# A change to a kernel

A Trainium2 kernel in raw Bass. Each change is traced through the code before it is run; then its result is given, and at the end why.

## The inputs

From the reference program:

~~~python
D_MODEL = 1024
BATCH = 1
SEQ = 512
DEPTH = 1
N_META = 16
GLA_H = 4
GLA_DK = D_MODEL // 2 // GLA_H
GLA_DV = D_MODEL // GLA_H
GLA_LR = 16
GLA_TAU = 16.0
GLA_CHUNK = 64
DSA_H = 16
DSA_DH = D_MODEL // DSA_H
DSA_Q_LORA = D_MODEL // 4
DSA_KV_LAT = D_MODEL // 8
IDX_H = 8
IDX_D = 64
TOPK_MAX = 256
QBLK = 128
ML_H = 4
ML_DK = D_MODEL // 2 // ML_H
ML_DV = D_MODEL // ML_H
ML_CONV = 4
ML_CHUNK = 64
T5_BUCKETS = 32
T5_MAX_DIST = 128
D_FF = 4 * D_MODEL
EPS = 1e-6
NEG = -1e30
COL_SPLITS = (
    GLA_H * GLA_DK, GLA_H * GLA_DK, GLA_H * GLA_DV, GLA_H * GLA_DV, GLA_LR,
    DSA_Q_LORA, DSA_KV_LAT, IDX_D, IDX_H,
    ML_H * ML_DK, ML_H * ML_DK, ML_H * ML_DV, ML_H * ML_DV, ML_H, ML_H,
    D_MODEL, D_MODEL, D_MODEL,
)
N_COLS = sum(COL_SPLITS)
kernel_name = "hybrid_gla_dsa_mlstm_trunk"
~~~

The reference program's inputs, by name, type and shape:

~~~text
x: float32 [1, 512, 1024]
meta_tokens: float32 [16, 1024]
t5_bias: float32 [32, 16]
g_pre_mix: float32 [1, 1024]
w_in: float32 [1, 1024, 9696]
b_in: float32 [1, 9696]
w_gla_a2: float32 [1, 16, 512]
b_gla_a: float32 [1, 512]
g_gla_head: float32 [1, 256]
w_br_gla: float32 [1, 1024, 1024]
g_dsa_q: float32 [1, 256]
w_dsa_uq: float32 [1, 256, 2048]
w_idx_q: float32 [1, 256, 512]
g_dsa_kv: float32 [1, 128]
w_dsa_uv: float32 [1, 16, 128, 64]
idx_ln_g: float32 [1, 64]
idx_ln_b: float32 [1, 64]
w_br_dsa: float32 [1, 1024, 1024]
ml_conv: float32 [1, 4, 1024]
ml_f_bias: float32 [1, 4]
g_ml_head: float32 [1, 256]
w_br_ml: float32 [1, 1024, 1024]
w_out: float32 [1, 1024, 1024]
g_post_mix: float32 [1, 1024]
g_pre_mlp: float32 [1, 1024]
w_up: float32 [1, 1024, 4096]
w_down: float32 [1, 4096, 1024]
g_post_mlp: float32 [1, 1024]
~~~

## The kernel

This version passes the check below. Parts that the changes do not touch are left out, as marked.

~~~python
import concourse.bass as bass
from concourse import mybir
from contextlib import ExitStack
FP32 = mybir.dt.float32
F32R = mybir.dt.float32r
BF16 = mybir.dt.bfloat16
U32 = mybir.dt.uint32
ACT = mybir.ActivationFunctionType
ALU = mybir.AluOpType
D = 1024
SEQ = 512
META = 16
ALL = META + SEQ
HALF = ALL // 2
P = 128
KT = D // P
QT = SEQ // P
HEADS = 4
DK = D // 2 // HEADS
DV = D // HEADS
# ... lines 21 to 23 left out
FF = 4 * D
# ... lines 25 to 29 left out
BIG = 1e30
# ... lines 31 to 94 left out
def plan():
# ... lines 96 to 133 left out
    for m in range(2):
        feature(f"gb{m}", "w_in", C_GATE + D + m * P)
# ... lines 136 to 143 left out
    def gate(name):
        m = int(name[2:])
        feature(name, "w_in", (C_MO if name[:2] == "mo" else C_GATE + D) + m * P)
# ... lines 147 to 173 left out
    for h in range(HEADS):
# ... lines 175 to 179 left out
        if h + 1 < HEADS:
            all_values(f"gv{h + 1}", C_GV + (h + 1) * DV)
# ... lines 182 to 187 left out
    for h in range(HEADS):
# ... lines 189 to 191 left out
        else:
            gates("tc", C_GATE + 2 * D, 0, 2)
        if h + 1 < HEADS:
            all_values(f"mv{h + 1}", C_MV + (h + 1) * DV)
    gates("tc", C_GATE + 2 * D, 2, 8)
# ... lines 197 to 228 left out
def build(nc, a, line, scratch, rows, out):
    chunks, real, tl = plan()
    ctx = ExitStack()
    with ctx:
# ... lines 233 to 236 left out
        def region(offset, specs):
            with ExitStack() as r:
                if offset:
                    r.enter_context(nc.sbuf_tensor(f"below_{specs[0][0]}", [P, offset // 4], FP32))
                return [r.enter_context(nc.sbuf_tensor(n, sh, dt)) for n, sh, dt in specs]
# ... lines 242 to 246 left out
        ones = sb("ones", [P, P])
# ... lines 248 to 259 left out
        YO = MIXO + KT * SEQ * 4
# ... lines 261 to 263 left out
        xh, xl, mix = region(XO, [("xh", [P, KT, ALL], F32R), ("xl", [P, KT, ALL], F32R), ("mix", [P, KT, SEQ], FP32)])
        rline, oh, t5 = region(MIXO, [("rline", [DSA_H, LPITCH], FP32), ("oh", [BUCKETS, LINE], FP32),
                                      ("t5", [BUCKETS, DSA_H], FP32)])
        (table, L, PT, PTm, kvT, kvn, kvm, keep, low, psm, prec, q4, qlat, S, top8, rl, wi, stage) = region(YO, [
# ... lines 268 to 272 left out
        hold = nc.dram_tensor("hold", (KT, P, SEQ), FP32).ap()
        (table4,) = region(YO, [("table4", [P, 2, ALL], FP32)])
        QO = KVO + (ALL + QT * P + P) * 4 + QT * ALL * 2 + 3 * 72 * 4 + 2 * P * 4
        SO = QO + DSA_H * SEQ * 4
        (uvw,) = region(SO, [("uvw", [P, DSA_H, 64], FP32)])
        kn, hsel, qmask, wtail, qtail = region(LO, [
            ("kn", [P, ALL], FP32), ("hsel", [IDX_H, P], FP32), ("qmask", [P, META], FP32), ("wtail", [P, META], FP32),
            ("qtail", [P, IDX_H // 2 * META], FP32)])
        cq, sq = region(QO + 4 * SEQ * 4, [("cq", [P, 2, SEQ], FP32), ("sq", [P, 2, SEQ], FP32)])
        cqh, cql = region(PTO, [("cqh", [P, 2, SEQ], F32R), ("cql", [P, 2, SEQ], F32R)])
        (qi,) = region(QO, [("qi", [P, 4, SEQ], FP32)])
        rk, ckv, ki, sqk = region(SO, [("rk", [P, ALL], FP32), ("ckv", [P, ALL], FP32), ("ki", [P, ALL], FP32),
                                       ("sqk", [P, ALL], FP32)])
        rq, xc = region(SO + QT * ALL * 4 + 64, [("rq", [P, SEQ], FP32), ("xc", [P, ALL], FP32)])
        X, Xm, grow, junk, brow, ss = region(QO, [
            ("X", [P, QT, D], FP32), ("Xm", [META, D], FP32), ("grow", [P, D], FP32), ("junk", [P, D], FP32),
            ("brow", [NROW, P], FP32), ("ss", [P, QT + 1], FP32)])
        mixh, mixl = region(XO, [("mixh", [P, KT, SEQ], F32R), ("mixl", [P, KT, SEQ], F32R)])
        yh, yl = region(YO, [("yh", [P, KT, SEQ], F32R), ("yl", [P, KT, SEQ], F32R)])
        AO = YO + 2 * KT * SEQ * 4
        (sgate, gtmp, vb, qh, ATm, kh, vh, vm, AT, sqo, rso, on, km) = region(AO, [
            ("sgate", [P, 2, SEQ], FP32), ("gtmp", [P, 2, SEQ], FP32), ("vb", [P, D], FP32),
            ("qh", [P, 2, SEQ], FP32), ("ATm", [P, SEQ], FP32), ("kh", [P, 2, ALL], FP32), ("vh", [P, 2, QT, DV], FP32),
            ("vm", [P, 2, DV], FP32), ("AT", [P, QT, SEQ], FP32),
            ("sqo", [P, 2, SEQ], FP32), ("rso", [P, SEQ], FP32), ("on", [P, 2, SEQ], FP32), ("km", [P, 2, P], FP32)])
        BO = AO + (2 * SEQ * 2 + D + 2 * SEQ + 2 * ALL + 2 * QT * DV + 2 * DV + QT * SEQ + SEQ + 2 * SEQ + SEQ + 2 * SEQ + 2 * P) * 4
        (a2, G, E, QL, KL, QQ, KHt, gt, gf, gch) = region(BO, [
            ("a2", [P, HEADS * DK], FP32),
            ("G", [P, 2, ALL], FP32), ("E", [P, SEQ], FP32), ("QL", [P, 2, SEQ // 2], FP32), ("KL", [P, 2, SEQ], FP32),
            ("QQ", [P, SEQ], FP32), ("KHt", [P, ALL - P], FP32), ("gt", [P, QT + 1], FP32), ("gf", [P, QT + 1], FP32),
            ("gch", [P, ALL], FP32)])
        (zc, cv, sgc, lf_, bcum_, M_, uT, uTt, fbias_, um_, Mb, Md, Wd, Mt, Wt, ATt, later_t) = region(BO, [
            ("zc", [P, ALL + 3], FP32), ("cv", [P, ALL], FP32), ("sgc", [P, ALL], FP32), ("lf", [P, ALL], FP32),
            ("bcum", [64 + HEADS, ALL], FP32), ("M", [64 + HEADS, ALL], FP32),
            ("uT", [P, QT, HEADS], FP32), ("uTt", [2 * META, HEADS], FP32),
# ... lines 308 to 314 stand in the diff
        GR = slice(64, 64 + HEADS)
        um = um_[GR, :]
        u, lf, bcum, M, fbias = small[GR, :], lf_[GR, :], bcum_[GR, :], M_[GR, :], fbias_[GR, :]
        NO = XO + 2 * KT * SEQ * 4
        nh, nl = region(NO, [("nh", [P, KT, SEQ], F32R), ("nl", [P, KT, SEQ], F32R)])
        UO = NO + 2 * KT * SEQ * 4
        (U,) = region(UO, [("U", [P, FT, SEQ], FP32)])
        xn, dg = region(UO, [("xn", [P, QT, D], FP32), ("dg", [P, QT, P], FP32)])
        uh, ul, rrow = region(XO, [("uh", [P, 4, SEQ], F32R), ("ul", [P, 4, SEQ], F32R), ("rrow", [P, SEQ], FP32)])
        gains, jk, ssf, hres = region(UO + FT * SEQ * 4, [
            ("gains", [P, 2, D], FP32), ("jk", [P, SEQ], FP32), ("ssf", [P, 3, QT, 2], FP32),
            ("hres", [P, QT, D], FP32)])
        def gate_store(m):
            return [vh[:, 0, 0:2, :].rearrange("p a b -> p (a b)"), vh[:, 0, 2:4, :].rearrange("p a b -> p (a b)"),
                    kh[:, 0, 0:SEQ], qh[:, 0, :], vb[:, 0:SEQ], vb[:, SEQ:D], AT[:, 0, :], AT[:, 1, :]][m]
        def Ls(v):
            return L[:, v % 6, :] if v % 6 < 4 else rl[:, v % 6 - 4, :]
        GP = [ctx.enter_context(nc.psum_tensor(f"GP{i}", [P, 1024], FP32)) for i in range(2)]
        PA = [ctx.enter_context(nc.psum_tensor(f"PA{i}", [P, 1024], FP32)) for i in range(2)]
        def bank(i):
            return PA[i // 2][:, (i % 2) * SEQ:(i % 2 + 1) * SEQ]
        def halves(ps, n=P):
            return ps[0:n, :].rearrange("p (a b) -> p a b", a=2)[:, :, 0:HALF]
        def two(t, n=P):
            return t[0:n, 0:ALL].rearrange("p (a b) -> p a b", a=2)
        def accumulators(name, hf, t):
            pair = GP if hf else PA
            return pair[t // 2][:, (t % 2) * SEQ:(t % 2 + 1) * SEQ]
        def cc(name, k=0, n=P):
            return col[0:n, ROWS[name] + k:ROWS[name] + k + 1]
        raw_in = [sem(f"raw_in{i}") for i in range(NRAW)]
        hi_done, split_done, gemm_done = sem("hi_done"), sem("split_done"), sem("gemm_done")
        gfree = [sem(f"gfree{i}") for i in range(2)]
        act_c, dve_c, pool_c = sem("act_chain"), sem("dve_chain"), sem("pool_chain")
        row_zero, ld_rows, ld_line = sem("row_zero"), sem("ld_rows"), sem("ld_line")
# ... lines 350 to 359 left out
        hold_out, ld_mo, mo_sig = sem("hold_out"), sem("ld_mo"), sem("mo_sig")
# ... lines 361 to 370 left out
        km_ok, sum_sq, av_ps, av_sq, av_ss, av_rs, on_ok = sem("km_ok"), sem("sum_sq"), sem("av_ps"), sem("av_sq"), sem("av_ss"), sem("av_rs"), sem("on_ok")
# ... lines 372 to 399 left out
        def _(sp):
# ... lines 401 to 403 left out
            for c in real:
# ... lines 405 to 445 left out
                if c["src"] == "w_down" and c["c0"] == 0 and c["k0"] == 0:
                    sp.wait_ge(h_ok, 2 * QT)
                    sp.dma_start(gains[:, 0, :], a["g_post_mlp"].broadcast_to([P, D])).then_inc(ld_g, 16)
# ... lines 449 to 455 left out
        def _(pool):
            nc.gpsimd.memset(grow[:, 0:3 * D // 4], 0.0).then_inc(grow_zero, 1)
# ... lines 458 to 463 left out
            nc.gpsimd.affine_select(out=later_neg[:, :], in_=later_neg[:, :], compare_op=ALU.is_ge, fill=-BIG, base=META,
                                    pattern=[[-1, META + P]], channel_multiplier=1).then_inc(pool_c, 1)
            nc.gpsimd.affine_select(out=later_bigT[:, :], in_=later_bigT[:, :], compare_op=ALU.is_ge, fill=BIG, base=0,
# ... lines 467 to 484 left out
            for c in real:
# ... lines 486 to 492 left out
                for at in range(0, n, PIECE):
                    to = min(at + PIECE, n)
                    part = nc.gpsimd.tensor_tensor(lo[:, at:to], src[:, at:to], hi[:, at:to].bitcast(FP32), ALU.subtract)
                part.then_inc(split_done, 1)
        @block.scalar
        def _(act):
            n = [0]
            def seq(ins):
                n[0] += 1
                ins.then_inc(act_c, 1)
                act.wait_ge(act_c, n[0])
            def lnexp():
                nc.scalar.preload_act_table_set("natural_log_exp_and_others")
            def inv_root(t, src, width, wait=False, add=True):
                seq(nc.scalar.activation(t, src, ACT.Ln, bias=eps[0:t.shape[0], :] if add else 0.0, scale=1.0 / width))
# ... lines 508 to 520 left out
            def input_norm(t):
# ... lines 522 to 524 left out
                seq(nc.scalar.activation(junk[0:n_, :], src, ACT.Square, accum_out=ss[0:n_, t:t + 1]))
                inv_root(ss[0:n_, t:t + 1], ss[0:n_, t:t + 1], D, wait=True).then_inc(rs_ok, 1)
            def input_high(t):
# ... lines 528 to 534 left out
                for hf in range(2):
                    act.wait_ge(xt_ps, 2 * t + hf + 1)
                    nc.scalar.activation(xh[:, 4 * hf:4 * hf + 4, META + t * P:META + (t + 1) * P],
                                         bank(2 * (t % 2) + hf).rearrange("p (f n) -> p f n", n=P), ACT.Copy).then_inc(xh_ok, 1)
# ... lines 539 to 576 left out
            def hold_in(m):
                if m:
                    act.wait_ge(hold_out, 16 * m)
                nc.scalar.activation(stage[:, :], ready(f"mo{m}")[:, 0:SEQ], ACT.Identity, bias=cc("mo", m)).then_inc(gfree[tl[f"mo{m}"].slot], 1)
            def hold_away(m):
                whole(f"mo{m}")
                act.dma_start(hold[m], stage[:, :]).then_inc(hold_out, 16)
# ... lines 584 to 664 left out
            for m in range(KT):
                act.wait_ge(uv_ps, m + 1)
                nc.scalar.activation(yh[:, m, :], bank(m % 4), ACT.Copy).then_inc(yh_b, 1)
# ... lines 668 to 674 left out
            act.dma_start(vb[:, :], a["b_in"][0:1, C_GV:C_GV + D].broadcast_to([P, D])).then_inc(ld_a, 16)
# ... lines 676 to 678 left out
            def gate_of(h):
# ... lines 680 to 685 left out
                seq(nc.scalar.activation(gch[:, :], gch[:, :], ACT.Exp, scale=-1.0))
# ... lines 687 to 692 left out
            def off(h):
# ... lines 694 to 698 left out
                seq(nc.scalar.activation(gt[:, :], g0[:, META - 1::P], ACT.Copy, scale=1.0 / 16.0))
# ... lines 700 to 703 left out
            def off_out(h):
                act.wait_ge(od_ps, 3 * h + 1)
                nc.scalar.activation(keysT, bank(0).rearrange("p (t n) -> p t n", t=QT), ACT.Copy).then_inc(od_ev, 1)
            def head_square(k, src):
                nc.scalar.activation(sqo[:, :, :], src, ACT.Square).then_inc(av_sq, 1)
            def head_norm(k):
                act.wait_ge(av_ss, k + 1)
                inv_root(rso[:, :], bank(2), DV).then_inc(av_rs, 1)
            def raw(h, v):
# ... lines 713 to 716 left out
                nc.scalar.activation(gtmp[:, v, :], ps[:, 0:SEQ], ACT.Identity, bias=cc("gr", m)).then_inc(gfree[tl[f"gr{m}"].slot], 1)
            def sigmoids(h):
                for v in range(2):
# ... lines 720 to 722 left out
                    nc.scalar.activation(sgate[:, v, :], gtmp[:, v, :], ACT.Sigmoid).then_inc(sg_ok, 1)
# ... lines 724 to 783 left out
            seq(nc.scalar.activation(lf, lf, ACT.Exp, scale=-1.0))
# ... lines 785 to 790 left out
            act.dma_start(vb[:, :], a["b_in"][0:1, C_MV:C_MV + D].broadcast_to([P, D])).then_inc(ld_v, 16)
# ... lines 792 to 832 left out
            def fetch_gates(h):
                act.wait_ge(y_ok, 8 + 2 * h)
                act.wait_ge(hold_out, 16 * KT)
# ... lines 836 to 844 left out
            def head_squares(h):
                act.wait_ge(av_ps, HEADS + h + 1)
                nc.scalar.activation(sqo[:, :, :], PA[0][:, :].rearrange("p (a b) -> p a b", a=2), ACT.Square).then_inc(av_sq, 1)
                act.wait_ge(dn_ok, h + 1)
                nc.scalar.activation(gtmp[:, 1, :], gtmp[:, 0, :], ACT.Square, scale=(2 * EPS) ** 0.5).then_inc(dn_sq, 1)
            def head_root(h):
                act.wait_ge(av_ss, HEADS + h + 1)
                inv_root(rso[:, :], bank(2), DV, add=False).then_inc(av_rs, 1)
# ... lines 853 to 894 left out
            for n_, g_ in enumerate(["g_post_mix", "g_pre_mlp"]):
                act.dma_start(gains[:, n_, :], a[g_].broadcast_to([P, D])).then_inc(ld_g, 16)
# ... lines 897 to 899 left out
            def first_half(k, t, src):
                seq(nc.scalar.activation(jk[:, :], src, ACT.Square, accum_out=ssf[:, k, t, 0:1]))
                return nc.scalar.activation(ssf[:, k, t, 0:1], ssf[:, k, t, 0:1], ACT.Identity, bias=eps[:, :], scale=1.0 / D)
            def root(k, t, src):
                seq(nc.scalar.activation(jk[:, :], src, ACT.Square, accum_out=ssf[:, k, t, 1:2]))
                seq(nc.scalar.activation(ssf[:, k, t, 0:1], ssf[:, k, t, 1:2], ACT.Ln, bias=ssf[:, k, t, 0:1], scale=1.0 / D))
# ... lines 906 to 918 left out
            def residual(t):
                act.wait_ge(h_ok, 2 * t + 1)
                seq(first_half(1, t, hres[:, t, 0:SEQ]))
# ... lines 922 to 924 left out
                seq(root(1, t, hres[:, t, SEQ:D]))
# ... lines 926 to 952 left out
            for t in range(QT):
# ... lines 954 to 956 left out
                seq(nc.scalar.activation(ssf[:, 2, t, 0:1], ssf[:, 2, t, 1:2], ACT.Ln, bias=ssf[:, 2, t, 0:1], scale=1.0 / D))
                nc.scalar.activation(ssf[:, 2, t, 0:1], ssf[:, 2, t, 0:1], ACT.Exp, scale=-0.5).then_inc(o_ss, 1)
        @block.vector
        def _(dve):
            n = [0]
            def seq(ins):
                n[0] += 1
                ins.then_inc(dve_c, 1)
                dve.wait_ge(dve_c, n[0])
# ... lines 966 to 974 left out
            tt, ts, stt = nc.vector.tensor_tensor, nc.vector.tensor_scalar, nc.vector.scalar_tensor_tensor
            nc.vector.memset(brow[:, :], 0.0).then_inc(row_zero, 1)
            nc.vector.memset(ones[:, :], 1.0).then_inc(ones_ok, 1)
            nc.vector.memset(grow[:, 3 * D // 4:D], 0.0).then_inc(grow_zero, 1)
# ... lines 979 to 983 left out
            def input_scaled(t):
                dve.wait_ge(rs_ok, t + 1)
                dve.wait_ge(ld_x[t], 16)
                if t == QT:
                    stt(Xm[:, :], Xm[:, :], ss[0:META, QT:QT + 1], GP[1][0:META, :], ALU.mult, ALU.mult).then_inc(xn_ok, 1)
                elif t == 0:
                    for c in (slice(0, SEQ), slice(SEQ, D)):
                        dve.wait_ge(gain_ps, 1 + c.start // SEQ)
                        ins = stt(X[:, t, c], X[:, t, c], ss[:, t:t + 1], GP[1][:, c], ALU.mult, ALU.mult)
                    ins.then_inc(xn_ok, 1)
                else:
                    stt(X[:, t, :], X[:, t, :], ss[:, t:t + 1], GP[1][:, :], ALU.mult, ALU.mult).then_inc(xn_ok, 1)
            def input_low(t):
                if t == QT:
                    dve.wait_ge(xh_ok, KT + 1)
                    tt(xl[:, :, 0:META], PA[1][:, 0:KT * META].rearrange("p (k m) -> p k m", m=META),
                       xh[:, :, 0:META].bitcast(FP32), ALU.subtract).then_inc(xl_ok, 1)
# ... lines 1001 to 1003 left out
                for hf in range(2):
                    dve.wait_ge(xh_ok, 2 * t + hf + 1)
                    c = slice(META + t * P, META + (t + 1) * P)
                    tt(xl[:, 4 * hf:4 * hf + 4, c], bank(2 * (t % 2) + hf).rearrange("p (f n) -> p f n", n=P),
                       xh[:, 4 * hf:4 * hf + 4, c].bitcast(FP32), ALU.subtract).then_inc(xl_ok, 1)
# ... lines 1009 to 1022 left out
            for k in range(2):
                seq(stt(cq[:, k, :], cq[:, k, :], cc("dq", k), rq[:, :], ALU.mult, ALU.mult))
            seq(nc.vector.tensor_copy(cqh[:, :, :], cq[:, :, :]))
            tt(cql[:, :, :], cq[:, :, :], cqh[:, :, :].bitcast(FP32), ALU.subtract).then_inc(cqs_ok, 1)
            dve.wait_ge(ssq_ps, 2)
            whole("ik")
            stt(two(xc), halves(PA[0]), -1.0 / P, two(ki), ALU.mult, ALU.add).then_inc(xc_ok, 1)
            dve.wait_ge(rk_ok, 1)
            dve.wait_ge(xc_ok, 1)
            seq(stt(kn[:, :], xc[:, :], cc("ig"), rk[:, :], ALU.mult, ALU.mult))
            ts(kn[:, :], kn[:, :], cc("ib"), None, ALU.add).then_inc(kn_ok, 1)
            dve.wait_ge(rk_ok, 2)
            stt(kvT[:, :], ckv[:, :], cc("dkv"), rk[:, :], ALU.mult, ALU.mult).then_inc(kvT_ok, 1)
# ... lines 1036 to 1038 left out
            nc.vector.tensor_reduce(out=qmask[:, :], in_=ident[:, :].rearrange("p (m q) -> p q m", q=META),
                                    axis=mybir.AxisListType.X, op=ALU.add).then_inc(tail_sel, 1)
            dve.wait_ge(kvn_ok, 3)
            dve.wait_ge(tail_sel, 2)
            stt(wtail[:, :], PA[0][:, WTO:WTO + META], IDX_H ** -0.5, qmask[:, :], ALU.mult, ALU.mult).then_inc(wtail_ok, 1)
            def topk(i, rounds):
# ... lines 1045 to 1047 left out
                for r in rounds:
                    if r == 0:
                        seq(tt(S[0:n_, i - 1, own], S[0:n_, i - 1, own], later_neg[0:n_, META:META + n_], ALU.add))
                    if r < TOPK // 8:
                        seq(nc.vector.max(top8[0:n_, :], sc))
                        seq(nc.vector.match_replace(sc, top8[0:n_, :], sc, MARK))
                    if r == TOPK // 8:
                        seq(ts(keep[0:n_, i - 1, 0:w], sc, MARK / 2, BIG, ALU.is_gt, ALU.mult))
# ... lines 1056 to 1058 left out
            for v in range(SCORES):
# ... lines 1060 to 1064 left out
                else:
                    dve.wait_ge(sc_acc, v)
                    stt(S[0:n_, i - 1, 0:w], rl[0:n_, v % 2, 0:w], wi[0:n_, i - 1, h:h + 1], S[0:n_, i - 1, 0:w],
                        ALU.mult, ALU.add).then_inc(sc_acc, 1)
# ... lines 1069 to 1079 left out
            def logits(v):
# ... lines 1081 to 1084 left out
                if i < QT:
                    r, w = TILE_ROWS[i], TILE_KEYS[i]
                    lg, bias = bank(v % 2)[0:r, 0:w], table[0:r, h, BIAS_AT[i]:BIAS_AT[i] + w]
# ... lines 1088 to 1091 left out
                nc.vector.tensor_tensor_reduce(out=Ls(v)[0:r, 0:w], in0=lg, in1=bias, scale=1.0, scalar=3e38, op0=ALU.add,
# ... lines 1093 to 1097 left out
            def normalised(g):
                i = g // NHEADS2
                r, w = TILE_ROWS[i] if i < QT else P, TILE_KEYS[i]
                dve.wait_ge(p_exp, 2 * g + 2)
                seq(nc.vector.reciprocal(prec[0:r, 2 * g:2 * g + 2], psm[0:r, 2 * g:2 * g + 2]))
                for v in (2 * g, 2 * g + 1):
                    ts(Ls(v)[0:r, 0:w], Ls(v)[0:r, 0:w], prec[0:r, v:v + 1], None, ALU.mult).then_inc(p_nrm, 1)
            for v in range(4):
                logits(v)
            inverted(0)
            for g in range(GROUPS):
                i = g // NHEADS2
                for n_, (tile_, r) in enumerate(rest[ranked_after(g):ranked_after(g + 1)]):
                    topk(tile_, [r])
                    if n_ == 0 and g + 1 < NORM_A:
                        inverted(g + 1)
                if i >= 2:
                    dve.wait_ge(pt_ps, g + 1)
                    dve.wait_ge(pv_ps, g - 1)
                    n_ = min(i, QT - 1) - 1
                    nc.vector.tensor_copy(PT[:, g % 2, 2:2 + n_, :],
                                          PA[1][:, SEQ:SEQ + n_ * 2 * P].rearrange("p (j n) -> p j n", j=n_)).then_inc(pt_d, 1)
                if NORM_A <= g + 1 < GROUPS:
                    normalised(g + 1)
                if g + 2 < GROUPS:
                    logits(2 * g + 4)
                    logits(2 * g + 5)
            for m in range(KT):
                dve.wait_ge(yh_b, m + 1)
                tt(yl[:, m, :], bank(m % 4), yh[:, m, :].bitcast(FP32), ALU.subtract).then_inc(yl_b, 1)
            nc.vector.memset(a2[:, :], 0.0).then_inc(a2_zero, 1)
            for m in range(KT):
                dve.wait_ge(gb_sig, m + 1)
                tt(mix[:, m, :], mix[:, m, :], ready(f"yb{m}")[:, 0:SEQ], ALU.mult).then_inc(gfree[tl[f"yb{m}"].slot], 1)
            nc.vector.memset(vm[:, :, :], 0.0)
# ... lines 1133 to 1138 stand in the diff
            dve.wait_ge(ld_a, 48)
            def values(name, h, part):
                if part < 2:
                    t = tl[f"{name}{h}{'AB'[part]}"]
                    ps = ready(f"{name}{h}{'AB'[part]}")
                    tt(vh[:, h % 2, 2 * part:2 * part + 2, :], ps[:, 0:2 * DV].rearrange("p (t n) -> p t n", t=2),
                       vb[:, h * DV:(h + 1) * DV].unsqueeze(1).broadcast_to([P, 2, DV]), ALU.add).then_inc(gfree[t.slot], 1)
                    return
                ps = ready(f"{name}{h}M")
                dve.wait_ge(f16_ok, 2)
                stt(vm[0:2 * META, h % 2, :], vb[0:2 * META, h * DV:(h + 1) * DV], first16[:, :], ps[0:2 * META, 0:DV], ALU.mult, ALU.add).then_inc(gfree[tl[f"{name}{h}M"].slot], 1)
            def q_in(h):
                ts(qg[:, h % 2, :, 0:P], ready(f"gq{h}")[:, 0:SEQ].rearrange("p (t n) -> p t n", t=QT), cc("gq", h), DK ** -0.5, ALU.add, ALU.mult).then_inc(gfree[tl[f"gq{h}"].slot], 1)
            def k_in(h):
                ts(two(kh[:, h % 2, :]), halves(ready(f"gk{h}")), cc("gk", h), None, ALU.add).then_inc(gfree[tl[f"gk{h}"].slot], 1)
            def forget(h):
                ps = ready(f"gg{h}")
                g0 = G[:, h % 2, :]
                dve.wait_ge(gg_l, h + 1)
                ts(two(g0), halves(ps), cc("a2", h), 0.0, ALU.add, ALU.min).then_inc(gfree[tl[f"gg{h}"].slot], 1)
            def forget_sums(h):
                g0 = G[:, h % 2, :]
                whole(f"gg{h}")
                seq(tt(gch[:, :], g0, gch[:, :], ALU.subtract))
                nc.vector.tensor_tensor_scan(g0[:, 0:META], ones[:, 0:META], gch[:, 0:META], 0.0, ALU.mult, ALU.add)
                for i in range(QT):
                    s0 = slice(META + i * P, META + (i + 1) * P)
                    ins = nc.vector.tensor_tensor_scan(g0[:, s0], ones[:, :], gch[:, s0], 0.0, ALU.mult, ALU.add)
                ins.then_inc(G_ok, 1)
            def parts(t, B):
                v = t.rearrange("p (n two b) -> p n two b", two=2, b=B)
                return v[:, :, 0, :], v[:, :, 1, :]
            def lv_write(h, l):
                B = LEVELS[l]
# ... lines 1173 to 1179 left out
                ins = tt(E[:, 0:SEQ // 2].rearrange("p (n b) -> p n b", b=B), up, mid, ALU.subtract)
# ... lines 1181 to 1183 left out
                tt(E[:, SEQ // 2:SEQ].rearrange("p (n b) -> p n b", b=B), mid, lo_, ALU.subtract).then_inc(lv_w, 1)
# ... lines 1185 to 1202 left out
            def lv_select(h, l):
# ... lines 1204 to 1209 left out
                if l < len(LEVELS) - 1:
                    B = LEVELS[l]
                    n_ = P - B
                    o_ = AT[0:n_, :, 0:P].rearrange("p t (n two b) -> p t n two b", two=2, b=B)[:, :, :, 1, :]
                    m_ = lm[0:n_, l, :].rearrange("p (n b) -> p n b", b=B).unsqueeze(1).broadcast_to([n_, QT, 64 // B, B])
                    d_ = bank(k % 4)[0:n_, 0:QT * 64].rearrange("p (t n b) -> p t n b", t=QT, b=B)
                    nc.vector.copy_predicated(o_, m_.bitcast(U32), d_).then_inc(lv_sel, 1)
                else:
                    single = l < len(LEVELS)
                    m_ = lm[:, l, :] if single else ident[:, :]
                    n_ = P // 2 if single else P
                    for hf in range(2):
                        o_ = AT[:, 2 * hf:2 * hf + 2, 1:P:2] if single else AT[:, 2 * hf:2 * hf + 2, 0:P]
                        d_ = bank(2 + hf)[:, 0:3 * P].rearrange("p (t n) -> p t n", t=2)
                        d_ = d_[:, :, P:P + n_] if single else d_[:, :, 0:P]
                        ins = nc.vector.copy_predicated(o_, m_.unsqueeze(1).broadcast_to([P, 2, n_]).bitcast(U32), d_)
                        if hf == 0:
                            seq(ins)
                    ins.then_inc(lv_sel, 1)
            def off(h):
                dve.wait_ge(od_e, 6 * h + 6)
                tt(KHt[:, :], KHt[:, :], kh[:, h % 2, 0:ALL - P], ALU.mult).then_inc(od_q, 1)
                dve.wait_ge(od_q, 6 * h + 1)
                twice(km[:, h % 2, 0:2 * META], KHt[:, 0:META], km_ok)
                qq = QQ[:, :].rearrange("p (t n) -> p t n", t=QT)
                tt(qq, qq, qg[:, h % 2, :, 0:P], ALU.mult).then_inc(od_q, 1)
                if h + 1 < HEADS:
                    values("gv", h + 1, 0)
                    forget_sums(h + 1)
                if h:
                    low_parts(0, h - 1)
                dve.wait_ge(od_ps, 3 * h + 2)
                nc.vector.tensor_copy(states[:, 0, :], bank(1)[:, 0:DV]).then_inc(od_q, 1)
                for j in range(QT - 1):
                    if j == 1:
                        dve.wait_ge(od_ps, 3 * h + 3)
# ... lines 1246 to 1254 stand in the diff
                    stt(on[:, v, :], src(v), cc(gname, v), rso[:, :], ALU.mult, ALU.mult).then_inc(on_ok, 1)
            def silus(h):
                for v in range(2):
                    m = 2 * h + v
                    dve.wait_ge(sg_ok, m + 1)
                    tt(sgate[:, v, :], gtmp[:, v, :], sgate[:, v, :], ALU.mult).then_inc(silu_ok, 1)
            def branch_out(base, h):
                dve.wait_ge(on_ok, base + 2 * h + 2)
                for v in range(2):
                    if base:
                        dve.wait_ge(mo_sig, 2 * h + v + 1)
                    else:
                        dve.wait_ge(silu_ok, 2 * h + v + 1)
                    tt(on[:, v, :], on[:, v, :], sgate[:, v, :], ALU.mult).then_inc(y_ok, 1)
            def low_parts(base, h):
                for v in range(2):
                    m = 2 * h + v
                    dve.wait_ge(ms_ok, base + m + 1)
                    tt(yl[:, m, :], on[:, v, :], yh[:, m, :].bitcast(FP32), ALU.subtract).then_inc(yl_b, 1)
            def finish(h):
                if h:
                    dve.wait_ge(ms_ok, 2 * h)
                    dve.wait_ge(yl_b, KT + 2 * h)
                scaled(h, "hg", lambda v: bank(v))
                branch_out(0, h)
            q_in(0)
            k_in(0)
            forget(0)
            forget_sums(0)
            for part in range(3):
                values("gv", 0, part)
            for h in range(HEADS):
                more = h + 1 < HEADS
                lv_write(h, 0)
# ... lines 1289 to 1326 left out
            def gate_rows_of(m):
                if m == 0:
                    nc.vector.memset(zc[:, 0:3], 0.0).then_inc(zpad, 1)
                    seq(nc.vector.memset(M_[GR, :], 1.0))
                    nc.vector.tensor_copy(bcum, small[96:96 + HEADS, :]).then_inc(ms_d, 1)
                    dve.wait_ge(ms_d, 1)
                    seq(ts(bcum, bcum, col[GR, ROWS["fb"]:ROWS["fb"] + 1], None, ALU.add))
                    nc.vector.memset(fbias, 0.0).then_inc(ms_d, 1)
                if m == 1:
                    dve.wait_ge(fl_ok, 1)
                    seq(ts(bcum, bcum, 0.0, None, ALU.min))
                    seq(tt(lf, bcum, lf, ALU.subtract))
                    seq(nc.vector.tensor_tensor_scan(bcum, M, lf, 0.0, ALU.mult, ALU.add))
                if m == 2:
                    seq(tt(u, u, bcum, ALU.subtract))
                    twice(um, u[:, SEQ:ALL], u_ok)
                    seq(nc.vector.tensor_tensor_scan(M, u, u, 0.0, ALU.max, ALU.max))
                    stt(bcum, bcum, -1.0, M, ALU.mult, ALU.subtract).then_inc(M_ok, 1)
# ... lines 1345 to 1352 left out
                if m == 5:
# ... lines 1354 to 1356 left out
                    stt(later_t[:, :], later_bigT[0:2 * META, 0:META], first16[:, :], later_bigT[0:2 * META, META:2 * META], ALU.mult, ALU.add).then_inc(ml_c, 1)
                if m == 6:
                    dve.wait_ge(uT_ps, 1)
                    nc.vector.tensor_copy(uT[:, :, :], bank(0)[:, 0:QT * HEADS].rearrange("p (t h) -> p t h", h=HEADS)).then_inc(uT_ok, 1)
                    nc.vector.tensor_copy(uTt[:, :], bank(0)[0:2 * META, QT * HEADS:(QT + 1) * HEADS]).then_inc(uT_ok, 1)
            def mixing(branch, name):
                for m in range(KT):
# ... lines 1364 to 1367 left out
                    tt(gtmp[:, m % 2, :], ready(f"{name}{m}")[:, 0:SEQ], gate_store(m), ALU.mult).then_inc(gfree[tl[f"{name}{m}"].slot], 1)
                    whole(f"{name}{m}")
                    tt(mix[:, m, :], mix[:, m, :], gtmp[:, m % 2, :], ALU.add).then_inc(mix_ok, 1)
                    if not branch:
                        gate_rows_of(m)
                    if branch:
                        dve.wait_ge(ms_ok, 16 + m + 1)
                        tt(mixl[:, m, :], mix[:, m, :], mixh[:, m, :].bitcast(FP32), ALU.subtract).then_inc(yl_b, 1)
            mixing(0, "ya")
            def conv(h, q):
# ... lines 1378 to 1383 left out
                seq(ts(cv[:, :], zc[:, 0:ALL], w(0), None, ALU.mult))
                for tap in range(1, 4):
                    ins = stt(cv[:, :], zc[:, tap:tap + ALL], w(tap), cv[:, :], ALU.mult, ALU.add)
                    if tap < 3:
                        seq(ins)
                ins.then_inc(cv_ok, 1)
            def conv_mul(h, q):
                k = 2 * h + q
                dve.wait_ge(cs_ok, k + 1)
                dve.wait_ge(cv_ok, k + 1)
                if q == 0:
                    stt(qh[:, h % 2, :], cv[:, META:ALL], DK ** -0.5, sgc[:, META:ALL], ALU.mult, ALU.mult).then_inc(qk_ok, 1)
                else:
                    tt(kh[:, h % 2, :], cv[:, :], sgc[:, :], ALU.mult).then_inc(qk_ok, 1)
                    dve.wait_ge(qk_ok, 2 * h + 2)
                    twice(km[:, h % 2, 0:2 * META], kh[:, h % 2, SEQ:ALL], km_ok)
            def masked(h):
                dve.wait_ge(mb_ok, 16 * (h + 1))
                tt(Md[:, :], Mb[:, :], later[:, :], ALU.add)
                tt(Mt[:, :], Mb[0:2 * META, SEQ - META:SEQ], later_t[:, :], ALU.add).then_inc(md_ok, 1)
            def weights_of(h, j):
                dve.wait_ge(s_ps, 4 * h + j + 1)
                if h and j == 0:
                    dve.wait_ge(av_ps, HEADS + h)
                b, w = bank((2 + j) % 4), SEQ - FROM[j]
                dve.wait_ge(w_ok, 8 * h + min(2 * j + 3, 8))
                tt(AT[:, j, 0:w], b[:, 0:w], Wd[:, j % 2, 0:w], ALU.mult).then_inc(at_ok, 1)
                if j == QT - 1:
                    tt(ATt[0:2 * META, :], b[0:2 * META, SEQ - META:SEQ], Wt[:, :], ALU.mult).then_inc(at_ok, 1)
            def weight_sums(h):
                dve.wait_ge(at_ok, 5 * h + 5)
                t = Wd[:, 0, :]
                seq(tt(t[:, FROM[1]:SEQ], AT[:, 0, FROM[1]:SEQ], AT[:, 1, 0:SEQ - FROM[1]], ALU.add))
                for j in (2, 3):
                    seq(tt(t[:, FROM[j]:SEQ], t[:, FROM[j]:SEQ], AT[:, j, 0:SEQ - FROM[j]], ALU.add))
                t = t[0:META, SEQ - META:SEQ]
                tt(t, t, ATt[0:META, :], ALU.add).then_inc(sum_w, 1)
            def denominator(h):
                dve.wait_ge(av_ps, HEADS + h + 1)
                dve.wait_ge(em_ok, h + 1)
                seq(tt(gtmp[:, 0, :], bank(3), emn[:, :], ALU.max))
                stt(gtmp[:, 0, :], bank(3), -1.0, gtmp[:, 0, :], ALU.mult, ALU.max).then_inc(dn_ok, 1)
            def head_sums(h):
# ... lines 1427 to 1433 stand in the diff
                    dve.wait_ge(yl_b, 2 * KT + 2 * h)
                scaled(HEADS + h, "hm", bank)
            for q in range(2):
                conv(0, q)
                conv_mul(0, q)
            dve.wait_ge(ml_c, 2)
            dve.wait_ge(ld_v, 16)
            for part in range(3):
                values("mv", 0, part)
            for h in range(HEADS):
                more = h + 1 < HEADS
                masked(h)
                if h:
                    head_scaled(h - 1)
                for j in range(2):
                    weights_of(h, j)
                if h:
                    branch_out(8, h - 1)
                weights_of(h, 2)
                weights_of(h, 3)
                weight_sums(h)
                if more:
                    conv(h + 1, 0)
                if h:
                    low_parts(8, h - 1)
                if more:
                    conv_mul(h + 1, 0)
                    conv(h + 1, 1)
                    values("mv", h + 1, 0)
                    conv_mul(h + 1, 1)
                denominator(h)
                head_sums(h)
                if more:
                    for part in range(1, 3):
                        values("mv", h + 1, part)
# ... lines 1469 to 1474 left out
            def add_to_residual(name, t, k, signal):
                for hf in range(2):
                    c = slice(hf * SEQ, (hf + 1) * SEQ)
                    seq(stt(xn[:, t, c], accumulators(name, hf, t), ssf[:, k, t, 0:1], gains[:, 0, c], ALU.mult, ALU.mult))
                    tt(hres[:, t, c], hres[:, t, c], xn[:, t, c], ALU.add).then_inc(signal, 1)
# ... lines 1480 to 1482 left out
            def residual_scaled(t, which=range(2)):
                dve.wait_ge(o_ss, t + 1)
                dve.wait_ge(g0_ok, t + 1)
                for hf in which:
                    c, ps = slice(hf * SEQ, (hf + 1) * SEQ), accumulators("out", hf, t)
                    if hf == 0:
                        stt(hres[:, t, c], ps, ssf[:, 0, t, 0:1], hres[:, t, c], ALU.mult, ALU.add).then_inc(h_ok, 1)
                    else:
                        seq(stt(ps, ps, ssf[:, 0, t, 0:1], gains[:, 0, c], ALU.mult, ALU.mult))
                        tt(hres[:, t, c], ps, hres[:, t, c], ALU.add).then_inc(h_ok, 1)
                    dve.wait_ge(h_ok, 2 * t + hf + 1)
                    tt(xn[:, t, c], hres[:, t, c], gains[:, 1, c], ALU.mult).then_inc(n_ok, 1)
            def low_norm(t):
                for hf in range(2):
                    dve.wait_ge(nh_ok, 2 * t + hf + 1)
                    c = slice(t * P, (t + 1) * P)
                    tt(nl[:, 4 * hf:4 * hf + 4, c], accumulators("out", hf, t).rearrange("p (f n) -> p f n", n=P),
                       nh[:, 4 * hf:4 * hf + 4, c].bitcast(FP32), ALU.subtract).then_inc(nl_ok, 1)
# ... lines 1501 to 1514 left out
            def hidden_low(k):
                dve.wait_ge(U_ok, k % FT + 1)
                dve.wait_ge(uh_ok, k + 1)
                tt(ul[:, k % 4, :], U[:, k % FT, :], uh[:, k % 4, :].bitcast(FP32), ALU.subtract).then_inc(ul_ok, 1)
            for m in range(FT):
                ps = ready(f"up{m}")
                stt(U[:, m, :], ps[:, 0:SEQ], 0.0, rrow[:, :], ALU.max, ALU.mult).then_inc(gfree[tl[f"up{m}"].slot], 1)
# ... lines 1522 to 1532 left out
            for t in range(QT):
                dve.wait_ge(d0_ss, QT + t + 1)
                r_ = ssf[:, 2, t, 0:1]
                seq(tt(xn[:, t, 0:SEQ], accumulators("down", 1, t), gains[:, 0, SEQ:D], ALU.mult))
                dve.wait_ge(o_ss, QT + t + 1)
                stt(hres[:, t, 0:SEQ], accumulators("down", 0, t), r_, hres[:, t, 0:SEQ], ALU.mult, ALU.add).then_inc(fin, 1)
                stt(hres[:, t, SEQ:D], xn[:, t, 0:SEQ], r_, hres[:, t, SEQ:D], ALU.mult, ALU.add).then_inc(fin, 1)
        @block.tensor
        def _(pe):
# ... lines 1542 to 1547 left out
            def gemm(name, part=None):
# ... lines 1549 to 1569 left out
                elif t.kind in ("V", "VM", "VT"):
                    s0 = chunks[t.chunks[0]]["hl"]
                    if t.kind != "V":
                        for k in range(KT):
                            w = slice(k * P, (k + 1) * P)
                            mm(ps[0:2 * META, 0:DV], xm[:, k, :], whi[:, s0:s0 + 2, w], start=(k == 0), stop=False)
                            ins = mm(ps[0:2 * META, 0:DV], xm[:, k, :], wlo[:, s0:s0 + 2, w], start=False, stop=(k == KT - 1))
                    tokens = [] if t.kind != "V" else [0, 1] if part is None else [part]
                    first = 0 if name[0] == "m" else META
                    for i in tokens:
                        tok = slice(first + (t.off + i) * P, first + (t.off + i + 1) * P)
                        o_ = ps[:, i * DV:(i + 1) * DV]
# ... lines 1582 to 1606 left out
            def transposed_in(t):
# ... lines 1608 to 1610 left out
                for hf in range(2):
                    for f in range(4):
                        ins = nc.tensor.transpose(bank(2 * (t % 2) + hf)[:, f * P:(f + 1) * P],
                                                  X[:, t, (4 * hf + f) * P:(4 * hf + f + 1) * P], ident[:, :])
                    ins.then_inc(xt_ps, 1)
            def warm(n, at):
                for _ in range(n):
                    mm(at, ones[:, :], ones[:, :], start=True, stop=True)
# ... lines 1619 to 1622 left out
            for c in (slice(0, SEQ), slice(SEQ, D)):
                mm(GP[1][:, c], ones[:, :], grow[:, c], start=True, stop=True).then_inc(gain_ps, 1)
# ... lines 1625 to 1656 left out
            def summed(ps, src):
                for b in range(2):
                    ins = mm(ps[:, b * SEQ:b * SEQ + HALF], ones[:, :], src[:, b * HALF:(b + 1) * HALF], start=True, stop=True)
# ... lines 1660 to 1679 left out
            for k in range(2):
                ins = mm(PA[0][:, 0:SEQ], ones[:, :], sq[:, k, :], start=(k == 0), stop=(k == 1))
# ... lines 1682 to 1740 left out
            def logits(v):
# ... lines 1742 to 1746 left out
                if i < QT:
                    r, w = TILE_ROWS[i], TILE_KEYS[i]
                    drop = keep[:, i - 1, 0:w] if i else later_big[0:r, 0:w]
                    mm(bank(v % 2)[0:r, 0:w], qlat[:, h, TILE_AT[i]:TILE_AT[i + 1]], kvT[:, 0:w], start=True, stop=False)
                    ins = mm(bank(v % 2)[0:r, 0:w], identb[0:r, 0:r], drop, start=False, stop=True)
# ... lines 1752 to 1819 left out
            for m in range(KT):
                if m >= 4:
                    pe.wait_ge(yl_b, m - 3)
                for s_ in range(2):
                    ins = mm(bank(m % 4)[64 * s_:64 * s_ + 64, :], uvw[:, 2 * m + s_, :], qlat[:, 2 * m + s_, :], start=True, stop=True)
                ins.then_inc(uv_ps, 1)
            pe.wait_ge(yl_b, KT - 2)
            gemm("yb0", 0)
            pe.wait_ge(yl_b, KT)
            gemm("yb0", 1)
            for m in range(1, KT):
                gemm(f"yb{m}")
            def level(h, l):
                k = 8 * h + l
                pe.wait_ge(lv_qk, 7 * h + l + 1)
                if l == len(LEVELS) - 1:
                    pe.wait_ge(lv_sel, k - 2)
                elif k >= 4:
                    pe.wait_ge(lv_sel, k - 3)
                if h and l == 0:
                    pe.wait_ge(on_ok, 2 * h)
                    pe.wait_ge(av_rs, h)
                for i in range(QT):
                    if l < len(LEVELS) - 1:
                        b = (7 * h + l) % 2
                        n_ = P - LEVELS[l]
                        ins = mm(bank(k % 4)[0:n_, i * 64:(i + 1) * 64], KL[:, b, i * P:i * P + n_], QL[:, b, i * 64:(i + 1) * 64],
                                 start=True, stop=True)
                    else:
                        w = P + P // 2
                        ins = mm(bank(2 + i // 2)[:, i % 2 * w:(i % 2 + 1) * w], kh[:, h % 2, META + i * P:META + (i + 1) * P],
                                 qg[:, h % 2, i, :], start=True, stop=True)
                ins.then_inc(lv_ps, 1 + (l == len(LEVELS) - 1))
            def weighted(h):
                for v in range(2):
                    for j in range(QT):
                        o_ = bank(v)[:, j * P:(j + 1) * P]
                        mm(o_, vh[:, h % 2, j, v * P:(v + 1) * P], AT[:, j, 0:P], start=True, stop=False)
                        ins = mm(o_, states[:, j, v * P:(v + 1) * P], QQ[:, j * P:(j + 1) * P], start=False, stop=True)
# ... lines 1859 to 1865 stand in the diff
            pe.wait_ge(gla_c, 2)
            for nm in ("gg0", "gv0A", "gv0B", "gv0M"):
                gemm(nm)
            for h in range(HEADS):
                def nxt(kind, part=None):
                    if h + 1 < HEADS:
                        gemm(f"{kind[0:2]}{h + 1}{kind[2:]}", part)
                    elif kind != "gg":
                        gemm({"gq": "ta0", "gk": "ta1", "gvA": "ta2", "gvB": "ta3", "gvM": "ta4"}[kind], part)
                evacuated(f"gq{h}", f"gk{h}")
                nxt("gq")
                if h:
                    squares(h - 1)
                nxt("gk")
                level(h, 0)
                nxt("gg")
                level(h, 1)
                gemm(f"gr{2 * h}", 0)
                level(h, 2)
                gemm(f"gr{2 * h}", 1)
                level(h, 3)
                gemm(f"gr{2 * h + 1}", 0)
                level(h, 4)
                gemm(f"gr{2 * h + 1}", 1)
                level(h, 5)
                nxt("gvA", 0)
                level(h, 6)
                nxt("gvA", 1)
                pe.wait_ge(lv_sel, 8 * h + 8)
                pe.wait_ge(od_q, 6 * h + 1)
                pe.wait_ge(km_ok, h + 1)
                nc.tensor.transpose(bank(0)[:, 0:P], km[:, h % 2, :], ident[:, :])
                for j in range(QT - 1):
                    ins = nc.tensor.transpose(bank(0)[:, (j + 1) * P:(j + 2) * P], KHt[:, META + j * P:META + (j + 1) * P], ident[:, :])
# ... lines 1900 to 1903 left out
                mm(bank(1)[:, 0:DV], keysT[:, 0, :], vm[:, h % 2, :], start=True, stop=True)
                for j in range(QT - 1):
                    o_ = bank(1 + (j + 1) // 2)[:, (j + 1) % 2 * DV:((j + 1) % 2 + 1) * DV]
# ... lines 1907 to 1922 left out
            for t in range(QT):
                nc.tensor.transpose(bank(0)[:, t * HEADS:(t + 1) * HEADS], u[:, t * P:(t + 1) * P], idg)
            nc.tensor.transpose(bank(0)[0:2 * META, QT * HEADS:(QT + 1) * HEADS], um, idg).then_inc(uT_ps, 1)
# ... lines 1926 to 1935 left out
            def scores(h, j):
# ... lines 1937 to 1940 left out
                b = bank((2 + j) % 4)
# ... lines 1942 to 1949 left out
            for h in range(HEADS):
# ... lines 1951 to 1973 left out
                for v in range(2):
                    c = slice(v * P, (v + 1) * P)
                    recalled(bank(v), lambda j: vh[:, h % 2, j, c], vm[:, h % 2, c])
                mm(bank(3)[:, 0:FROM[1]], ones[:, :], AT[:, 0, 0:FROM[1]], start=True, stop=True)
                pe.wait_ge(sum_w, h + 1)
                mm(bank(3)[:, FROM[1]:SEQ], ones[:, :], Wd[:, 0, FROM[1]:SEQ], start=True, stop=True).then_inc(av_ps, 1)
# ... lines 1980 to 2035 left out
            for t in range(QT):
                ins = mm(accumulators("out", 0, 0)[:, t * P:(t + 1) * P], ones[:, :], dg[:, t, :], start=True, stop=True)
# ... lines 2038 to 2067 left out
def kernel(**inputs):
# ... lines 2069 to 2083 left out
    out = nc.dram_tensor("out_h", (1, SEQ, D), FP32, kind="ExternalOutput").ap()
# ... lines 2085 to 2087 left out
~~~

## The check

Each version is built for the chip and then run in the instruction-level simulator with its race detector on. The run must end, and the outputs must be finite and agree with the reference within bounds. A version can fail by a data race, a semaphore race, a deadlock, NaN or inf, wrong values, a read of memory that it has not written, or a refusal by the build. The simulator fills memory that was never written with NaN and refuses most reads of bytes that still belong to an earlier tile.

## Change 1, to the kernel above

~~~diff
--- before.py
+++ after.py
@@ -308,7 +308,9 @@
             ("fbias", [64 + HEADS, 1], FP32), ("um", [64 + HEADS, 2 * META], FP32), ("Mb", [P, SEQ], FP32), ("Md", [P, SEQ], FP32), ("Wd", [P, 2, SEQ], FP32),
             ("Mt", [2 * META, META], FP32), ("Wt", [2 * META, META], FP32), ("ATt", [P, META], FP32),
             ("later_t", [2 * META, META], FP32)])
+        (onesr,) = region(BO + (6 * ALL + 4 * SEQ + 120) * 4, [("onesr", [P, P], F32R)])
         later = ATm
+        (sqr,) = region(AO + (7 * SEQ + D + 2 * ALL + 2 * QT * DV + 2 * DV + QT * SEQ) * 4, [("sqr", [P, 2, SEQ], F32R)])
         (qg,) = region(AO + (4 * SEQ + D) * 4, [("qg", [P, 2, QT, P + P // 2], FP32)])
         states, keysT = AT[:, :, P:P + DV], AT[:, :, P + DV:SEQ]
         emn = lf_[:, 0:SEQ]
@@ -1133,6 +1135,8 @@
             nc.vector.memset(km[:, :, :], 0.0)
             nc.vector.memset(AT[:, :, :], 0.0)
             nc.vector.memset(KL[:, :, :], 0.0)
+            dve.wait_ge(hold_out, 16 * KT)
+            nc.vector.tensor_copy(onesr[:, :], ones[:, :])
             nc.vector.memset(KHt[:, :], 0.0).then_inc(gla_c, 1)
             dve.wait_ge(gla_c, 1)
             nc.vector.tensor_copy(small[0:2 * META, HALF:ALL], small[2 * META:4 * META, HALF:ALL]).then_inc(gla_c, 1)
@@ -1246,9 +1250,13 @@
                     dve.wait_ge(od_q, 6 * h + 3 + j)
                     u_ = bank(1 + (j + 1) // 2)[:, (j + 1) % 2 * DV:((j + 1) % 2 + 1) * DV]
                     stt(states[:, j + 1, :], states[:, j, :], gf[:, j + 1:j + 2], u_, ALU.mult, ALU.add).then_inc(od_q, 1)
+            def sum_parts():
+                seq(nc.vector.tensor_copy(sqr[:, 1, :], sqo[:, 0, :]))
+                tt(sqr[:, 0, :], sqo[:, 0, :], sqr[:, 1, :].bitcast(FP32), ALU.subtract).then_inc(sum_sq, 1)
             def sum_squares(k):
                 dve.wait_ge(av_sq, k + 1)
-                tt(sqo[:, 0, :], sqo[:, 0, :], sqo[:, 1, :], ALU.add).then_inc(sum_sq, 1)
+                seq(tt(sqo[:, 0, :], sqo[:, 0, :], sqo[:, 1, :], ALU.add))
+                sum_parts()
             def scaled(k, gname, src):
                 dve.wait_ge(av_rs, k + 1)
                 for v in range(2):
@@ -1427,7 +1435,8 @@
                 dve.wait_ge(av_sq, HEADS + h + 1)
                 seq(tt(sqo[:, 0, :], sqo[:, 0, :], sqo[:, 1, :], ALU.add))
                 dve.wait_ge(dn_sq, h + 1)
-                stt(sqo[:, 0, :], gtmp[:, 1, :], BIG, sqo[:, 0, :], ALU.min, ALU.add).then_inc(sum_sq, 1)
+                seq(stt(sqo[:, 0, :], gtmp[:, 1, :], BIG, sqo[:, 0, :], ALU.min, ALU.add))
+                sum_parts()
             def head_scaled(h):
                 if h:
                     dve.wait_ge(ms_ok, 8 + 2 * h)
@@ -1859,7 +1868,8 @@
                 return ins
             def squares(k):
                 pe.wait_ge(sum_sq, k + 1)
-                mm(bank(2), ones[:, :], sqo[:, 0, :], start=True, stop=True).then_inc(av_ss, 1)
+                mm(bank(2), onesr[:, :], sqr[:, 1, :], start=True, stop=False)
+                mm(bank(2), onesr[:, :], sqr[:, 0, :], start=False, stop=True).then_inc(av_ss, 1)
             gemm("gq0")
             gemm("gk0")
             pe.wait_ge(ld_a, 48)
~~~

### Trace

1. The hunks in order.
- Hunk 1: two new F32R views, `onesr` [128,128] at `BO + (6*ALL + 4*SEQ + 120)*4` and `sqr` [128,2,512] at an offset from `AO`.
- Hunk 2: VectorE gains `wait_ge(hold_out, 16 * KT)` and a copy `ones` → `onesr`, ahead of the `KHt` memset that increments `gla_c`.
- Hunk 3: new `sum_parts`, which writes `sqr[:,1]` and `sqr[:,0]` and increments `sum_sq`. The add in `sum_squares` moves into `seq`.
- Hunk 4: the `stt` in `head_sums` moves into `seq`, then calls `sum_parts`.
- Hunk 5: `squares(k)` becomes two F32R matmuls into `bank(2)`, with `av_ss` on the second.

2. Which bytes does `sqr` cover? In the `AO` list, the tensors before `sqo` are, in words per partition:
- sgate 1024, gtmp 1024, vb 1024, qh 1024, ATm 512, kh 1056, vh 2048, vm 512, AT 2048.
- That is `7*SEQ + D + 2*ALL + 2*QT*DV + 2*DV + QT*SEQ` = 3584+1024+1056+2048+512+2048 = 10272 words.

This is exactly the offset of `sqr`. So `sqr[:,0,:]` is `sqo[:,0,:]` and `sqr[:,1,:]` is `sqo[:,1,:]`, byte for byte, under a second name and dtype. `rso` begins at 11296 and is untouched.

3. Are the values right under that alias?
- After the add, `sqo[:,0]` holds the sum s and `sqo[:,1]` is dead.
- The copy writes hi(s) into `sqr[:,1]`, over the dead half, and `seq` waits for it.
- The subtract reads `sqo[:,0]` and `sqr[:,1]` and writes s − hi into `sqr[:,0]`, element for element in place.
- The first matmul has `start=True` and the second accumulates onto the same bank and columns, giving ones·hi + ones·lo.

Both matmul operands are F32R, the pairing used for `whi`/`wlo`. Arithmetically the sum is preserved.

4. Does each read name the tensor that last wrote those bytes? Trip k=0:
- ScalarE `head_square` writes `sqo[:, :, :]`, and VectorE adds under `sqo`.
- The copy writes words 512..1023 under `sqr`. These now belong to `sqr`, and the subtract reads them as `sqr[:,1,:]`.
- The subtract reads words 0..511 as `sqo[:,0,:]`, which still own them, then writes them as `sqr`.
- TensorE reads both halves as `sqr`, both written under that name.

On k=1, and likewise on k=4 and k=7 through `head_squares`, ScalarE rewrites the whole of `sqo` before any `sqo` read. No read meets foreign or unwritten bytes.

5. Is TensorE's new read of the second half ordered against ScalarE's next Square?
- `head_norm(k)` waits `av_ss >= k + 1`, and `head_root(h)` waits `av_ss >= HEADS + h + 1`.
- `av_ss` now fires on the second matmul. The Trainium skill, "TensorE: Matmul & The Clock Gate", states that matmuls finish in program order, so that increment covers the first matmul as well.
- The whole-tensor Square of the next head had to follow TensorE's read of `sqo[:,0]` already, and that guard is tied to the same increment.
- The call order of `head_square` and `head_norm` lies in lines left out.
- `level(h,0)` also waits `av_rs >= h`, which follows `head_norm(h-1)`.

VectorE's writes of `sqr` on trip k+1 follow `av_sq >= k+2`, so they follow that Square.

6. Semaphore counts. `sum_sq` still gets one increment per call: 1..4 for the GLA heads and 5..8 for `head_sums`, matched by `pe.wait_ge(sum_sq, k + 1)`. The increment sits on the subtract, which is issued after the `seq` wait on the copy, so both halves are complete when TensorE starts. The added `seq` calls advance `n[0]` and `dve_c` together, so those counts hold.

7. Where does `onesr` lie? The offset is 3168+2048+120 = 5336 words from `BO`, up to 5464.
- GLA list: a2 512, G 1056, E 512, QL 512, KL 1024, QQ 512, KHt 400, gt 5, gf 5, gch 528. The total is 5066, so it ends below 5336.
- mLSTM list: zc 531, five tensors of 528 (2640), uT 16, uTt 4, fbias 1, um 32, Mb 512, Md 512, Wd 1024, Mt/Wt/ATt/later_t 64. The total is 5336, exactly the start of `onesr`.

With packed allocation there is no overlap. Padding would shift that end: rounding each tensor to 8 words adds 5 (zc), 4 (uTt) and 7 (fbias), and would push `later_t` onto the first 16 words of `onesr`. The passing code computes offsets such as `SO = QO + DSA_H * SEQ * 4` and `BO` as plain sums, and the Trainium skill, "SBUF — State Buffer", requires only element-size alignment. The allocator's rule is not printed, so the printed numbers stand: the tensors are adjacent and disjoint.

8. What used those bytes earlier? The `YO` region (`table` … `wi`, `stage`) starts lower and its sizes are left out.
- `stage` is last in that list. ScalarE's `hold_away` DMAs read it and increment `hold_out` by 16 each, for m = 0..7, giving 128.
- The new wait for `16 * KT` = 128 is the full count of all eight DMAs, so no partial count meets it. `fetch_gates` waits for the same value.
- Each DMA m follows `wait_ge(hold_out, 16 * m)` in `hold_in`, so only one is in flight.

The copy into `onesr` therefore follows the last read of `stage`. The other DSA tensors are finished by then: VectorE has passed `ready("yb7")`, behind TensorE's `uv` matmuls.

9. Can the new wait hang? `hold_in` and `hold_away` are defined in ScalarE's early part (line 577), before the `yh` copies at 665 that VectorE consumes ahead of this point. The calls are in lines left out. `plan` has `gate("mo…")` near line 144, ahead of the `gv` loop at 174. The printed order places the hold DMAs before the GLA phase, so none depends on `gla_c`.

10. Is `onesr` ordered before TensorE's read, and its source ready?
- `ones` was set by VectorE's early memset, with many `seq` waits since.
- The copy carries no increment of its own. `gla_c` comes from the following `KHt` memset, the same arrangement that covers the `km`, `AT` and `KL` memsets.
- Beyond that, VectorE executes many `seq` waits before the first `sum_sq` increment, and `squares(0)` waits for that increment.
- The neighbouring memsets touch `KL` and `KHt`, both below word 5066.

11. Space and legality. `onesr` adds 512 bytes per partition at `BO + 21344`. The total cannot be formed because `XO` is left out, though the later `hres` region reaches XO+144 KiB and beyond. Both copies are SBUF to SBUF on VectorE with an F32R output, as for `cqh`.

12. Weighing. No fault follows from the printed lines. Three possible ones remain:
- padding that overlaps `later_t` and `onesr`;
- a build objection to FP32 and F32R writes on shared bytes;
- the hold DMAs being issued later than they appear.

The riskiest new access is the write of `onesr` over the old `stage` area, closed by `dve.wait_ge(hold_out, 16 * KT)`. The forecast is that the version passes.

Verdict before the run: it passes the check (chance of passing: 77 in 100).

### Result

The version read memory that it had not written, or went out of bounds.

~~~text
RuntimeError: Attempt to read data for sbuf tensor onesr (id: 130) accessed memory that's potentially conflicting with
  - later_t (line 241, 
~~~

## Trying a fix

Step 7 found it: rounding to 8 words puts `later_t` at words 5336 to 5352 of `BO`, where `onesr` starts. The message, cut after "line 241,", names both. Repair: `onesr` in the same list, free of hand sums. The sizes before `sqo` are multiples of 8, so `sqr` stays.

~~~diff
--- before.py
+++ after.py
@@ -302,5 +302,5 @@
             ("QQ", [P, SEQ], FP32), ("KHt", [P, ALL - P], FP32), ("gt", [P, QT + 1], FP32), ("gf", [P, QT + 1], FP32),
             ("gch", [P, ALL], FP32)])
-        (zc, cv, sgc, lf_, bcum_, M_, uT, uTt, fbias_, um_, Mb, Md, Wd, Mt, Wt, ATt, later_t) = region(BO, [
+        (zc, cv, sgc, lf_, bcum_, M_, uT, uTt, fbias_, um_, Mb, Md, Wd, Mt, Wt, ATt, later_t, onesr) = region(BO, [
             ("zc", [P, ALL + 3], FP32), ("cv", [P, ALL], FP32), ("sgc", [P, ALL], FP32), ("lf", [P, ALL], FP32),
             ("bcum", [64 + HEADS, ALL], FP32), ("M", [64 + HEADS, ALL], FP32),
@@ -308,6 +308,5 @@
             ("fbias", [64 + HEADS, 1], FP32), ("um", [64 + HEADS, 2 * META], FP32), ("Mb", [P, SEQ], FP32), ("Md", [P, SEQ], FP32), ("Wd", [P, 2, SEQ], FP32),
             ("Mt", [2 * META, META], FP32), ("Wt", [2 * META, META], FP32), ("ATt", [P, META], FP32),
-            ("later_t", [2 * META, META], FP32)])
-        (onesr,) = region(BO + (6 * ALL + 4 * SEQ + 120) * 4, [("onesr", [P, P], F32R)])
+            ("later_t", [2 * META, META], FP32), ("onesr", [P, P], F32R)])
         later = ATm
         (sqr,) = region(AO + (7 * SEQ + D + 2 * ALL + 2 * QT * DV + 2 * DV + QT * SEQ) * 4, [("sqr", [P, 2, SEQ], F32R)])
~~~

The allocator now places `onesr` after `later_t`, at words 5352 to 5480, so the `later_t` write of `gate_rows_of(5)` leaves it whole. The GLA list still ends below it, and `hres` already reaches higher, so the space total does not grow. One risk remains: `hres` covers these bytes, and its load is left out; if it does not follow the last `squares`, it races. The loads likely come after the last head. Chance of passing: 82 in 100.

The patched version passed the check.

The run confirms that `onesr` after `later_t` in one list ends the overlap; the patched version was not run on a chip. The patch cures the fault, adds no ordering and gives up nothing of the change. The forecast's space claim and its "`hres` covers these bytes" rest on the left-out `MIXO` and `FT`, and the order of the `hres` loads is a guess at left-out lines. `sqr` keeps its hand-summed offset, whose terms need no rounding.

## Why change 1 failed

The deciding rule is the check's: most reads of bytes last written under another tensor are refused, and this matmul's read of `onesr` is one of them. `onesr` is written once, before the GLA heads; `gate_rows_of(5)` later runs `stt(later_t[:, :], ...)`, and the next `squares` reads `onesr`. Before the change no tensor was kept there across that write. A chip would be harmed (not run): mask values from `later_bigT` would replace ones on partitions 0 to 31, corrupting part of the mLSTM sums.

The trace in hindsight. Step 7 computed the fault and then dropped it, closing with "the printed numbers stand: the tensors are adjacent and disjoint". It assumed packed allocation, and its two supports were weak.

The terms of the `BO` sum are all multiples of 8 words, so that sum cannot tell packed from rounded placement. The Trainium skill's SBUF page gives the alignment an operand needs, and an address that meets it can still lie inside another tensor. The margin was zero, and the list holds sizes 531, 4 and 1.

The GLA total of 5066 is likewise unpadded (5072 rounded), without effect. Step 8 asked who used the bytes of `onesr` before its write, and step 10 whether that write comes before TensorE's read. Neither asked which later write, up to the last read of `onesr`, reaches those bytes. Step 12 then wrongly named the write over the old `stage` area as the riskiest access. Its other two suspicions concern lines that the patched version keeps unchanged, and they raised no failure there.

To carry over. When a new tensor is placed at a hand-computed offset right after a list of tensors, recompute the list's end with each tensor's size rounded up to the allocator's alignment. If that end lies past the offset, itself rounded up likewise, the two tensors overlap, and this is a fault where one of them is written between a write of the other's shared bytes and a read that needs them. While the alignment is not known, a zero margin in packed sizes does not show that the tensors are disjoint.
